# Feed-forward tail and per-layer-embedding phase: earlier operand loads, interleaved first down-projection block, deferred gate epilogue, and work moved to the Pool engine

A Trainium2 kernel in raw Bass for eight cores, reviewed for correctness before it was run.

## The reference

~~~python
import jax, jax.numpy as jnp
from jax import lax
import numpy as np
D_MODEL = 2048
BATCH = 4
SEQ = 2048
DEPTH = 1
D_MIX = D_MODEL
D_CONV = D_MIX // 2
D_MLSTM = D_MIX - D_CONV
N_MLSTM_HEADS = 4
DV_HEAD = D_MLSTM // N_MLSTM_HEADS
DQK_HEAD = DV_HEAD // 2
D_QK = N_MLSTM_HEADS * DQK_HEAD
CONV_WIDTH = 3
CHUNK = 64
D_FF = 5632
D_PLE = 256
EPS = 1e-6
D_IN_PROJ = 3 * D_CONV + 2 * D_QK + 2 * D_MLSTM + 2 * N_MLSTM_HEADS
kernel_name = "hymba_style_shortconv_mlstm_convffn_ple"
def rmsnorm(x, g):
    xf = x.astype(jnp.float32)
    y = xf * lax.rsqrt(jnp.mean(xf * xf, axis=-1, keepdims=True) + EPS)
    return (y * g.astype(jnp.float32)).astype(x.dtype)
def causal_dwconv3(u, w):
    S = u.shape[1]
    up = jnp.pad(u, ((0, 0), (CONV_WIDTH - 1, 0), (0, 0)))
    y = up[:, 0:S] * w[0]
    for j in range(1, CONV_WIDTH):
        y = y + up[:, j:j + S] * w[j]
    return y
def mlstm_chunkwise(q, k, v, ig, fg):
    Bn, H, S, dk = q.shape
    dv = v.shape[-1]
    nc = S // CHUNK
    def to_chunks(a):
        a = a.astype(jnp.float32).reshape((Bn, H, nc, CHUNK) + a.shape[3:])
        return jnp.moveaxis(a, 2, 0)
    logf = jax.nn.log_sigmoid(fg.astype(jnp.float32))
    logi = ig.astype(jnp.float32)
    xs = (to_chunks(q), to_chunks(k), to_chunks(v), to_chunks(logf), to_chunks(logi))
    causal = jnp.tril(jnp.ones((CHUNK, CHUNK), dtype=bool))
    def step(carry, xs_c):
        C, n, m = carry
        qb, kb, vb, lf, li = xs_c
        b = jnp.cumsum(lf, axis=-1)
        dlog = b[..., :, None] - b[..., None, :] + li[..., None, :]
        dlog = jnp.where(causal, dlog, -jnp.inf)
        inter = b + m[..., None]
        m_t = jnp.maximum(inter, jnp.max(dlog, axis=-1))
        dw = jnp.exp(dlog - m_t[..., None])
        a_inter = jnp.exp(inter - m_t)
        s = jnp.einsum('bhtd,bhsd->bhts', qb, kb) * dw
        num = (a_inter[..., None] * jnp.einsum('bhvd,bhtd->bhtv', C, qb)
               + jnp.einsum('bhts,bhsv->bhtv', s, vb))
        den = a_inter * jnp.einsum('bhd,bhtd->bht', n, qb) + jnp.sum(s, axis=-1)
        den = jnp.maximum(jnp.abs(den), jnp.exp(-m_t))
        h = num / den[..., None]
        b_tot = b[..., -1]
        wlog = b_tot[..., None] - b + li
        m_new = jnp.maximum(b_tot + m, jnp.max(wlog, axis=-1))
        a_prev = jnp.exp(b_tot + m - m_new)
        w = jnp.exp(wlog - m_new[..., None])
        C_new = a_prev[..., None, None] * C + jnp.einsum('bhs,bhsv,bhsd->bhvd', w, vb, kb)
        n_new = a_prev[..., None] * n + jnp.einsum('bhs,bhsd->bhd', w, kb)
        return (C_new, n_new, m_new), h
    init = (jnp.zeros((Bn, H, dv, dk), jnp.float32),
            jnp.zeros((Bn, H, dk), jnp.float32),
            jnp.zeros((Bn, H), jnp.float32))
    _, hs = lax.scan(step, init, xs)
    return jnp.moveaxis(hs, 0, 2).reshape(Bn, H, S, dv)
def hybrid_mixer(h, w_in, b_igate, b_fgate, short_conv_w, mh_norm_g, w_out):
    Bn, S, _ = h.shape
    proj = h @ w_in
    idx = np.cumsum([D_CONV, D_CONV, D_CONV, D_QK, D_QK, D_MLSTM, D_MLSTM, N_MLSTM_HEADS]).tolist()
    gb, gc, u, q, k, v, o, ig, fg = jnp.split(proj, idx, axis=-1)
    y_conv = gb * causal_dwconv3(gc * u, short_conv_w)
    def heads(a, d):
        return a.reshape(Bn, S, N_MLSTM_HEADS, d).transpose(0, 2, 1, 3)
    qh = heads(q, DQK_HEAD) * (DQK_HEAD ** -0.5)
    kh = heads(k, DQK_HEAD)
    vh = heads(v, DV_HEAD)
    igh = (ig.astype(jnp.float32) + b_igate.astype(jnp.float32)).transpose(0, 2, 1)
    fgh = (fg.astype(jnp.float32) + b_fgate.astype(jnp.float32)).transpose(0, 2, 1)
    hm = mlstm_chunkwise(qh, kh, vh, igh, fgh).transpose(0, 2, 1, 3)
    hm = hm * lax.rsqrt(jnp.mean(hm * hm, axis=-1, keepdims=True) + EPS)
    hm = hm.reshape(Bn, S, D_MLSTM) * mh_norm_g.astype(jnp.float32)
    y_m = (jax.nn.sigmoid(o.astype(jnp.float32)) * hm).astype(h.dtype)
    return jnp.concatenate([y_conv, y_m], axis=-1) @ w_out
def conv_ffn(h, w_up, ffn_conv_w, ffn_conv_b, w_down):
    up = causal_dwconv3(h @ w_up, ffn_conv_w) + ffn_conv_b
    g, u = jnp.split(up, 2, axis=-1)
    return (jax.nn.silu(g) * u) @ w_down
def setup_inputs(seed: int = 0) -> dict:
    key = jax.random.key(seed)
    ks = jax.random.split(key, 20)
    f32 = jnp.float32
    nrm = lambda k, shape, s: jax.random.normal(k, shape, f32) * s
    H = N_MLSTM_HEADS
    return {
        "x": nrm(ks[0], (BATCH, SEQ, D_MODEL), 1.0),
        "p": nrm(ks[1], (DEPTH, BATCH, SEQ, D_PLE), 1.0),
        "norm_mix_g": 1.0 + nrm(ks[2], (DEPTH, D_MODEL), 0.1),
        "w_in": nrm(ks[3], (DEPTH, D_MODEL, D_IN_PROJ), D_MODEL ** -0.5),
        "b_igate": nrm(ks[4], (DEPTH, H), 0.1) - 1.0,
        "b_fgate": nrm(ks[5], (DEPTH, H), 0.5) + 3.0,
        "short_conv_w": nrm(ks[6], (DEPTH, CONV_WIDTH, D_CONV), CONV_WIDTH ** -0.5),
        "mh_norm_g": 1.0 + nrm(ks[7], (DEPTH, D_MLSTM), 0.1),
        "w_out": nrm(ks[8], (DEPTH, D_MIX, D_MODEL), D_MIX ** -0.5),
        "norm_ffn_g": 1.0 + nrm(ks[9], (DEPTH, D_MODEL), 0.1),
        "w_up": nrm(ks[10], (DEPTH, D_MODEL, 2 * D_FF), D_MODEL ** -0.5),
        "ffn_conv_w": nrm(ks[11], (DEPTH, CONV_WIDTH, 2 * D_FF), CONV_WIDTH ** -0.5),
        "ffn_conv_b": nrm(ks[12], (DEPTH, 2 * D_FF), 0.01),
        "w_down": nrm(ks[13], (DEPTH, D_FF, D_MODEL), D_FF ** -0.5),
        "norm_ple_g": 1.0 + nrm(ks[14], (DEPTH, D_MODEL), 0.1),
        "w_ple_gate": nrm(ks[15], (DEPTH, D_MODEL, D_MODEL), D_MODEL ** -0.5),
        "w_ple_proj": nrm(ks[16], (DEPTH, D_PLE, D_MODEL), D_PLE ** -0.5),
        "final_norm_g": 1.0 + nrm(ks[17], (D_MODEL,), 0.1),
    }
def reference(x, p, norm_mix_g, w_in, b_igate, b_fgate, short_conv_w, mh_norm_g, w_out,
              norm_ffn_g, w_up, ffn_conv_w, ffn_conv_b, w_down, norm_ple_g, w_ple_gate,
              w_ple_proj, final_norm_g):
    for i in range(DEPTH):
        h = rmsnorm(x, norm_mix_g[i])
        x = x + hybrid_mixer(h, w_in[i], b_igate[i], b_fgate[i], short_conv_w[i],
                             mh_norm_g[i], w_out[i])
        h = rmsnorm(x, norm_ffn_g[i])
        x = x + conv_ffn(h, w_up[i], ffn_conv_w[i], ffn_conv_b[i], w_down[i])
        h = rmsnorm(x, norm_ple_g[i])
        gate = jax.nn.sigmoid((h @ w_ple_gate[i]).astype(jnp.float32)).astype(x.dtype)
        x = x + gate * (p[i] @ w_ple_proj[i])
    return rmsnorm(x, final_norm_g)
~~~

## The kernel before

This version passed the check below.

Parts that the change does not touch are left out, as marked.

~~~python
import contextlib
import numpy as np
import concourse.bass as bass
import concourse.mybir as mybir
from concourse.bass_utils import run_bass_kernel_spmd
F32 = mybir.dt.float32
BF16 = mybir.dt.bfloat16
AF = mybir.ActivationFunctionType
ALU = mybir.AluOpType
EPS = 1e-6
NS = 4
N_DMA_SEMS = 8
C_G1, C_G2, C_G3, C_GF = 0, 16, 32, 48
C_SCW = 64
C_FCW = 88
C_FCB = 352
C_BIF = 440
C_GMH = 448
C_TRI = 1472
C_ONE = 1600
C_IDN = 1728
NCST = 1856
# ... lines 23 to 39 left out
ENGS = ("pe", "act", "dve", "pool", "sp")
class Prog:
    def __init__(self, nc):
        self.nc = nc
        self.ops = {e: [] for e in ENGS}
    def op(self, eng, fn, reads=(), writes=(), dma=False):
        o = Op(eng, fn, dma)
        deps = []
# ... lines 48 to 74 left out
        return o
    def alias(self, new, olds):
        for r in olds:
            for d in ([r.writer] if r.writer is not None else []) + list(r.readers.values()) + r.rdma:
                new.rdma.append(d)
    def emit(self):
        nc = self.nc
        with contextlib.ExitStack() as st:
            esem = {e: st.enter_context(nc.semaphore("s_" + e)) for e in ENGS}
            dsem = {e: [st.enter_context(nc.semaphore("d_%s%d" % (e, i))) for i in range(N_DMA_SEMS)]
                    for e in ("sp", "act", "pool")}
            for e in ENGS:
                cnt = 0
# ... lines 88 to 98 left out
            def run(e, eng):
                seen = {}
                nd = 0
                for o in self.ops[e]:
                    waits = {}
                    for d in o.deps:
                        k = id(d.sem)
                        if k not in waits or waits[k][1] < d.val:
                            waits[k] = (d.sem, d.val)
                    if o.is_dma:
                        if nd >= N_DMA_SEMS:
                            k = id(o.sem)
                            v = o.val - 16
                            if k not in waits or waits[k][1] < v:
                                waits[k] = (o.sem, v)
                        nd += 1
# ... lines 115 to 125 left out
            def _(eng):
                run("pe", eng)
            @block.scalar
            def _(eng):
# ... lines 130 to 134 left out
            def _(eng):
                run("pool", eng)
            @block.sync
            def _(eng):
                run("sp", eng)
def build_nc(debug=()):
    nc = bass.Bass("TRN2", target_bir_lowering=False)
    dt_in = lambda n, s: nc.dram_tensor(n, s, F32, kind="ExternalInput").ap()
# ... lines 143 to 153 left out
    outT = nc.dram_tensor("outT", [2048, 1024], F32, kind="ExternalOutput").ap()
    dbg_out = {}
    for name, shape in debug:
        dbg_out[name] = nc.dram_tensor("dbg_" + name, list(shape), F32, kind="ExternalOutput").ap()
    kview = lambda w: w.rearrange("(k p) n -> p k n", p=128)
    w_ppv, pTv, outTv = map(kview, (w_pp, pT, outT))
    blk = lambda wb, cb, kc=16: wb[cb].rearrange("p (k n) -> p k n", k=kc)
    slab_off = {}
    _o = 0
# ... lines 163 to 167 left out
    P = Prog(nc)
    sb = nc.alloc_sbuf_tensor
    cst = sb("cst_sb", [128, NCST], F32)
    cbf = sb("cbf", [128, 256], BF16)
    ones_bf = cbf[:, 0:128]
    ident_bf = cbf[:, 128:256]
    wsl = sb("wsl", [128, NS, 4096], BF16)
    hT = sb("hT", [128, 16, 1152], BF16)
    arena = sb("arena", [128, 16416], F32)
    yTt = sb("yT", [128, 16416], BF16)
    NE = 7296
    regE = sb("regE", [128, NE], F32)
    psA = nc.alloc_psum_tensor("psA", [128, 3, 512], F32)
    psB = nc.alloc_psum_tensor("psB", [128, 3, 512], F32)
    psC = nc.alloc_psum_tensor("psC", [128, 512], F32)
    psD = nc.alloc_psum_tensor("psD", [128, 1024], BF16)
    RpsA = [Res("psA%d" % i) for i in range(3)]
    RpsB = [Res("psB%d" % i) for i in range(3)]
    RpsC = Res("psC")
    RpsD = Res("psD")
    RpsDh = [Res("psDh0"), Res("psDh1")]
    banksA = [(psA[:, i, :], RpsA[i]) for i in range(3)]
    banksB = [(psB[:, i, :], RpsB[i]) for i in range(3)]
    pools = {"tm": banksA + banksB, "fm": [(psA, RpsA), (psB, RpsB)], "tmi": 0, "fmi": 0}
    def set_pools(tm, fm):
        pools["tm"] = tm
        pools["fm"] = fm
    Rcst = Res("cst")
    Rcbf = Res("cbf")
    RhT = [Res("hT%d" % k) for k in range(16)]
    ar_bf = arena[:, :].bitcast(BF16)
    slab = [arena[:, 0:4096].rearrange("p (k n) -> p k n", k=16),
            arena[:, 4096:8192].rearrange("p (k n) -> p k n", k=16)]
    Rslab = [Res("slab0"), Res("slab1")]
    slab_p = [arena[:, 2048 * i:2048 * (i + 1)].rearrange("p (k n) -> p k n", k=16) for i in range(4)]
    Rslab_p = [Res("slabp%d" % i) for i in range(4)]
    k_tm = ar_bf[:, 0:4608].rearrange("p (t n) -> p t n", t=9)
    vw = ar_bf[:, 4608:13824].rearrange("p (t h n) -> p t h n", t=9, h=4)
    kT = ar_bf[:, 13824:18432].rearrange("p (h n) -> p h n", h=4)
    qT = ar_bf[:, 18432:23040].rearrange("p (h n) -> p h n", h=4)
    og = ar_bf[:, 23040:32256].rearrange("p (t n) -> p t n", t=9)
    k_tm_p = ar_bf[:, 18432:22016].rearrange("p (t n) -> p t n", t=7)
    vw_p = ar_bf[:, 22016:29184].rearrange("p (t h n) -> p t h n", t=7, h=4)
    RqT = [Res("qT%d" % h) for h in range(4)]
    RkT = [Res("kT%d" % h) for h in range(4)]
    Rk_tm = [Res("k_tm%d" % t) for t in range(9)]
    Rvw = [Res("vw%d" % t) for t in range(9)]
    Rog = [Res("og%d" % t) for t in range(9)]
    Rk_tm_p = [Res("k_tm_p%d" % t) for t in range(7)]
    Rvw_p = [Res("vw_p%d" % t) for t in range(7)]
    resAB = Rk_tm + Rvw + RkT
    resC = RqT + Rog
    resCp = Rk_tm_p + Rvw_p
    xres = arena[:, 0:16416].rearrange("p (k n) -> p k n", k=16)
    Rxres = [Res("xres%d" % k) for k in range(16)]
    yT = yTt[:, :].rearrange("p (k n) -> p k n", k=16)
    RyT = [Res("yT%d" % k) for k in range(16)]
    hTp = yTt[:, 0:16 * 896].rearrange("p (k n) -> p k n", k=16)
    RhTp = [Res("hTp%d" % k) for k in range(16)]
    aT = yTt[:, 0:16 * 1024].rearrange("p (k n) -> p k n", k=16)
    RaT = [Res("aT%d" % k) for k in range(16)]
    ppw = yTt[:, 0:4096].rearrange("p (k n) -> p k n", k=2)
    Rppw = Res("ppw")
    pTb = yTt[:, 4096:6144].rearrange("p (k n) -> p k n", k=2)
    RpTb = Res("pTb")
    e_bf = regE[:, :].bitcast(BF16)
    E32 = regE[:, 0:1024].rearrange("p (h n) -> p h n", h=4)
    Cbf = e_bf[:, 2048:3072].rearrange("p (h n) -> p h n", h=4)
    Sm = e_bf[:, 3072:3584].rearrange("p (h n) -> p h n", h=4)
    ym = e_bf[:, 3584:4608]
    junk = regE[:, 2304:2560]
    so = [2560]
    def small(n):
        v = regE[:, so[0]:so[0] + n]
        so[0] += n
        return v
    class GateSet:
        def __init__(self, T, tag):
            self.T = T
            r3 = lambda v: v.rearrange("p (t n) -> p t n", t=T)
            self.gates = r3(small(8 * T))
            self.etmp = r3(small(4 * T))
            self.nlf = r3(small(4 * T))
            self.arg = r3(small(4 * T))
            self.wp = r3(small(4 * T))
            self.ebt = r3(small(4 * T))
            self.ebs = r3(small(4 * T))
            o = so[0]
            self.wpb = e_bf[:, 2 * o:2 * o + 4 * T].rearrange("p (t n) -> p t n", t=T)
            so[0] += 2 * T
            mk = lambda n: Res(n + tag)
            self.Rgates, self.Retmp, self.Rnlf, self.Rarg = mk("gates"), mk("etmp"), mk("nlf"), mk("arg")
            self.Rwp, self.Rwpb, self.Rebt, self.Rebs = mk("wp"), mk("wpb"), mk("ebt"), mk("ebs")
        def all_res(self):
            return [self.Rgates, self.Retmp, self.Rnlf, self.Rarg, self.Rwp, self.Rwpb, self.Rebt, self.Rebs]
    Gp = GateSet(7, "_p")
    Gx = GateSet(9, "_x")
    En = small(4)
    d1 = small(4); d2 = small(4); d3 = small(4); rec = small(4); cc = small(4)
    ss = small(4); t1 = small(4); t2 = small(4); lnr = small(4); rr = small(4); rowsc = small(4)
    nbf = e_bf[:, 2 * so[0]:2 * so[0] + 4]; so[0] += 2
    rs_col = small(8)
    Rrs_col = Res("rs_col")
    rs = small(512)
    assert so[0] <= 4100
    RE32 = [Res("E32_%d" % h) for h in range(4)]
    RCbf = [Res("Cbf_%d" % h) for h in range(4)]
    RSm = Res("Sm"); Rym = Res("ym"); Rjunk = Res("junk")
    REn = Res("En"); Rnbf = Res("nbf")
# ... lines 277 to 289 left out
    Rupu = [Res("upu0"), Res("upu1")]
    rs2 = regE[:, 4140:5166]
    acc = regE[:, 5166:6192]
    tmpq = regE[:, 6192:7218]
    unr = [acc, tmpq]
    Rrs2 = Res("rs2"); Racc = Res("acc"); Rtmpq = Res("tmpq")
    Runr = [Res("unr0"), Res("unr1")]
    sgt = [regE[:, 0:512], regE[:, 512:1024]]
    ppt = [regE[:, 1024:1536], regE[:, 1536:2048]]
    Rsgt = [Res("sgt0"), Res("sgt1")]
    Rppt = [Res("ppt0"), Res("ppt1")]
    cs = lambda off, n=1: cst[:, off:off + n]
    triM = cst[:, C_TRI:C_TRI + 128]
    onesF = cst[:, C_ONE:C_ONE + 128]
# ... lines 304 to 306 left out
    def wget(i):
        while wstate["issued"] < min(i + NS, len(wq)):
            j = wstate["issued"]
            src, kc, ncol = wq[j]
            dst = wsl[:, j % NS, 0:kc * ncol].rearrange("p (k n) -> p k n", k=kc)
            o = P.op("pool", lambda e, dst=dst, src=src: e.dma_start(out=dst, in_=src),
                     writes=[Rslot[j % NS]], dma=True)
            if j < NS and wstate.get("gate") is not None:
                g = wstate["gate"]
                g.signal = True
                o.deps.append(g)
            wstate["issued"] += 1
        src, kc, ncol = wq[i]
        return wsl[:, i % NS, 0:kc * ncol].rearrange("p (k n) -> p k n", k=kc), Rslot[i % NS]
    tasks = []
    def task(src, kc, ncol, fn):
        tasks.append(("w", (src, kc, ncol), fn))
    def call(fn):
        tasks.append(("c", None, fn))
    def run_tasks():
        for t in tasks:
            if t[0] == "w":
                wq.append(t[1])
        n = 0
        for t in tasks:
            if t[0] == "w":
                slot, rs_ = wget(n)
                n += 1
                t[2](slot, rs_)
            else:
                t[2]()
    def tap(name, ap, reads):
        if name in dbg_out:
            P.op("pool", lambda e: e.dma_start(out=dbg_out[name], in_=ap), reads=reads, writes=[Res("dbg")], dma=True)
    def rstd_from_psum(ps_ap, out_rs, Rps, Rout, div):
        P.op("act", lambda e: e.activation(out=out_rs, in_=ps_ap, func=AF.Ln, bias=EPS, scale=1.0 / div),
             reads=[Rps], writes=[Rout])
        P.op("act", lambda e: e.activation(out=out_rs, in_=out_rs, func=AF.Exp, scale=-0.5),
             reads=[Rout], writes=[Rout])
    def norm_slab(c0, s, n, goff, dst, Rdst, W=256):
        w = min(W, n - s * W)
        if W == 256:
            sl = slab[s % 2][:, :, 0:w]
            Rs = Rslab[s % 2]
        else:
            sl = slab_p[s % 4][:, :, 0:w]
            Rs = Rslab_p[s % 4]
        so_, _w = slab_off[(c0, s)]
        assert _w == w
        o = P.op("sp", lambda e: e.dma_start(out=sl, in_=xsl[:, so_:so_ + 16 * w].rearrange("p (k n) -> p k n", k=16)),
                 writes=[Rs], dma=True)
        if c0 == 0 and s == 3:
            wstate["gate"] = o
        sq = sqd[:, :, 0:w]
        P.op("act", lambda e: e.activation(out=sq, in_=sl, func=AF.Square), reads=[Rs], writes=[Rsqd])
        for k in range(16):
            P.op("pe", lambda e, k=k: e.matmul(psC[:, 0:w], lhsT=ones_bf, rhs=sqd[:, k, 0:w], start=(k == 0), stop=(k == 15)),
                 reads=[Rsqd, Rcbf], writes=[RpsC])
        rstd_from_psum(psC[:, 0:w], rs[:, 0:w], RpsC, Rrs, 2048.0)
        for k in range(16):
            if True:
                P.op("dve", lambda e, k=k: e.scalar_tensor_tensor(
                    out=dst[:, k, s * W:s * W + w], in0=sl[:, k, :], scalar=cs(goff + k), in1=rs[:, 0:w],
                    op0=ALU.mult, op1=ALU.mult), reads=[Rs, Rrs, Rcst], writes=[Rdst[k]])
            else:
                Rk = Res("slabk")
                P.op("pool", lambda e, k=k: e.tensor_scalar(out=sl[:, k, :], in0=sl[:, k, :], scalar1=cs(goff + k), scalar2=None, op0=ALU.mult),
                     reads=[Rs, Rcst], writes=[Rk])
                P.op("pool", lambda e, k=k: e.tensor_tensor(out=dst[:, k, s * 256:s * 256 + w], in0=sl[:, k, :], in1=rs[:, 0:w], op=ALU.mult),
                     reads=[Rs, Rk, Rrs], writes=[Rdst[k]])
    def prefix_slab(s):
# ... lines 378 to 380 left out
        o = P.op("sp", lambda e: e.dma_start(out=sl, in_=xsl[:, so_:so_ + 16 * 128].rearrange("p (k n) -> p k n", k=16)),
                 writes=[Rs], dma=True)
        if s == 3:
            wstate["gate"] = o
# ... lines 385 to 391 left out
    def prefix_rs():
        P.op("act", lambda e: e.activation(out=rs_col[:, 0:7], in_=psC[:, 64:71], func=AF.Ln, bias=EPS, scale=1.0 / 2048.0),
             reads=[RpsC], writes=[Rrs_col])
        P.op("act", lambda e: e.activation(out=rs_col[:, 0:7], in_=rs_col[:, 0:7], func=AF.Exp, scale=-0.5),
             reads=[Rrs_col], writes=[Rrs_col])
    def sumsq_hook(f, col0, w, first):
        if first:
            P.op("act", lambda e: e.activation(out=acc[:, 0:w], in_=xres[:, f, col0:col0 + w], func=AF.Square),
# ... lines 400 to 405 left out
    def next_bank():
# ... lines 407 to 409 left out
        return b
    def next_group():
        fm = pools["fm"]
        g = fm[pools["fmi"] % len(fm)]
        pools["fmi"] += 1
        return g
    def tok_major_proj(slot, Rs, src, Rsrc, tile_list, ncol, evac):
        for t in tile_list:
# ... lines 418 to 422 left out
            evac(t, ps[:, 0:ncol], Rp)
    def feat_major_proj(slot, Rs, j, src, Rsrc, kc, col_slices, Rsrc_fn=None, k_outer=False):
        ps, Rb = next_group()
        if k_outer:
# ... lines 427 to 437 left out
    def gate_math(G):
        T = G.T
# ... lines 440 to 458 left out
    def if_task(G, src, Rsrc, rsc=None):
        T = G.T
# ... lines 461 to 478 left out
    def v_task(G, src, Rsrc, vwb, Rvwb, h, rsc=None):
        def consume(slot, Rs):
            def evac(t, ps, Rp):
                if rsc is None:
                    P.op("dve", lambda e: e.tensor_scalar(out=vwb[:, t, h, :], in0=ps, scalar1=G.wp[:, t, h:h + 1], scalar2=None,
# ... lines 484 to 490 left out
    def k_task(G, src, Rsrc, kb, Rkb, j, with_kT, rsc=None):
        def consume(slot, Rs):
            def evac(t, ps, Rp):
                if rsc is None:
                    P.op("act", lambda e: e.activation(out=kb[:, t, 256 * j:256 * (j + 1)], in_=ps, func=AF.Copy),
# ... lines 496 to 520 left out
    def o_task(j):
        def consume(slot, Rs):
            def evac(t, ps, Rp):
                P.op("act", lambda e: e.activation(out=junk[:, 0:256], in_=ps, func=AF.Sigmoid), reads=[Rp], writes=[Rjunk])
                P.op("dve", lambda e: e.tensor_tensor(out=og[:, t, 256 * j:256 * (j + 1)], in0=junk[:, 0:256],
# ... lines 526 to 537 left out
    def mlstm_part1(G, T):
# ... lines 539 to 555 left out
        S = Rsm
# ... lines 557 to 653 left out
    def setup():
        P.op("sp", lambda e: e.dma_start(out=cst[:, :], in_=cst_d[:, :]), writes=[Rcst], dma=True)
        P.op("dve", lambda e: e.tensor_copy(out=cbf[:, 0:128], in_=cst[:, C_ONE:C_ONE + 128]), reads=[Rcst], writes=[Rcbf])
        P.op("dve", lambda e: e.tensor_copy(out=cbf[:, 128:256], in_=cst[:, C_IDN:C_IDN + 128]), reads=[Rcst], writes=[Rcbf])
    call(setup)
    for s in range(7):
        call(lambda s=s: prefix_slab(s))
    call(prefix_rs)
    def ext_norm_alias():
        for r in Rslab:
            P.alias(r, Rslab_p)
    call(ext_norm_alias)
    ext_slabs = [lambda s=s: norm_slab(896, s, 1152, C_G1, hT, RhT) for s in range(5)]
    if_task(Gp, hTp, RhTp, rs_col)
    for h in range(4):
        v_task(Gp, hTp, RhTp, vw_p, Rvw_p, h, rs_col)
        call(ext_slabs[h])
    k_task(Gp, hTp, RhTp, k_tm_p, Rk_tm_p, 0, False, rs_col)
    call(ext_slabs[4])
    k_task(Gp, hTp, RhTp, k_tm_p, Rk_tm_p, 1, False, rs_col)
    call(lambda: tap("hT", hT[:, 0, 0:1152], RhT))
    def phase_c_begin():
        for r in resAB:
            P.alias(r, Rslab)
        set_pools(banksB, [(psB, RpsB)])
    call(phase_c_begin)
    sweep = [lambda T=T: mlstm_update(Gp, T, k_tm_p, Rk_tm_p, vw_p, Rvw_p, T == 6) for T in range(7)]
    call(sweep[0])
    if_task(Gx, hT, RhT)
    for h in range(4):
        call(sweep[1 + h])
        v_task(Gx, hT, RhT, vw, Rvw, h)
    for j in range(2):
        call(sweep[5 + j])
        k_task(Gx, hT, RhT, k_tm, Rk_tm, j, True)
    def phase_d_begin():
        for r in resC:
            P.alias(r, resCp)
        set_pools(banksA + banksB, [(psA, RpsA), (psB, RpsB)])
    call(phase_d_begin)
    for j in range(2):
        q_task(j)
    for j in range(4):
        o_task(j)
    def phase_e_begin():
        for r in conv_res:
            P.alias(r, [Rsqd])
        for r in RyT:
            P.alias(r, RhTp)
        set_pools(banksB, [(psB, RpsB)])
    call(phase_e_begin)
    conv_list = []
    for b in range(4):
        conv_list += [("gc", b), ("u", b), ("gb", b)]
    ci = 0
    for T in range(9):
        call(lambda T=T: mlstm_part1(Gx, T))
        second = conv_task(conv_list[ci][0], conv_list[ci][1], True); ci += 1
        if T < 8:
            call(lambda T=T: mlstm_update(Gx, T, k_tm, Rk_tm, vw, Rvw, True))
        call(lambda T=T: mlstm_transposes(T))
        call(second)
        if T < 3:
            conv_task(conv_list[ci][0], conv_list[ci][1], False); ci += 1
    assert ci == 12
    call(lambda: tap("yT", yTt[:, 0:16416], RyT))
    def xreload():
        set_pools(banksA + banksB, [(psA, RpsA), (psB, RpsB)])
        for k in range(16):
            P.alias(Rxres[k], resAB + resC + Rslab)
        for k4 in range(4):
            P.op("sp", lambda e, k4=k4: e.dma_start(out=xres[:, 4 * k4:4 * k4 + 4, :],
                                                    in_=xr[:, 4104 * k4:4104 * (k4 + 1)].rearrange("p (k n) -> p k n", k=4)),
                 writes=Rxres[4 * k4:4 * k4 + 4], dma=True)
        for r in (Racc, Rtmpq, Rrs2):
            P.alias(r, conv_res + mlstm_small_res)
    call(xreload)
    x_slices = [(342 * s, 342) for s in range(3)]
    own_slices = [(0, 512), (512, 512)]
    three = lambda v: v.rearrange("p (s n) -> p s n", s=3)
    two = lambda v: v.rearrange("p (s n) -> p s n", s=2)
    Rrs2s = [Res("rs2s%d" % si) for si in range(3)]
    Rtl = Res("tbl")
    def table_preload():
        P.op("act", lambda e: e.activation(out=regE[:, 4110:4111], in_=cst[:, C_ONE:C_ONE + 1], func=AF.Ln), reads=[Rcst], writes=[Rtl])
    def pre_scale(f, col0, w, goff):
        P.op("act", lambda e: e.activation(out=hT[:, f, 0:w], in_=xres[:, f, col0:col0 + w], func=AF.Identity, scale=cs(goff + f)),
             reads=[Rxres[f], Rcst], writes=[RhT[f]])
    def sumsq_finish(slices, Rout):
        for si, (s0, w) in enumerate(slices):
            P.op("pe", lambda e, s0=s0, w=w: e.matmul(psC[:, 0:w], lhsT=onesF, rhs=acc[:, s0:s0 + w], start=True, stop=True),
                 reads=[Racc, Rcst], writes=[RpsC])
            rstd_from_psum(psC[:, 0:w], rs2[:, s0:s0 + w], RpsC, Rout[si], 2048.0)
    def wout_task(b):
        def consume(slot, Rs):
            if b == 0:
                table_preload()
            for j in range(2):
                f = 2 * b + j
                ps, Rb = feat_major_proj(slot, Rs, j, yT, RyT, 16, x_slices)
                P.op("dve", lambda e, ps=ps, f=f: e.tensor_tensor(out=three(xres[:, f, :]), in0=ps[:, :, 0:342],
                                                                  in1=three(xres[:, f, :]), op=ALU.add),
                     reads=Rb + [Rxres[f]], writes=[Rxres[f]])
                pre_scale(f, 0, 1026, C_G2)
                sumsq_hook(f, 0, 1026, f == 0)
        task(blk(w_out_b, b), 16, 256, consume)
    for b in range(8):
        wout_task(b)
    def ffn_begin():
        tap("x1", arena[:, 0:16416], Rxres)
        for si in range(3):
            P.alias(Rrs2s[si], [Rrs2])
        for r in RaT:
            P.alias(r, RyT)
        for r in Rupg + Rupu:
            P.alias(r, conv_res + mlstm_small_res)
    call(ffn_begin)
    groups = [(0, 16), (16, 16), (32, 12)]
    ust = {"n": 0}
    def conv_evac(ps, Rb, dst, Rdst, cidx):
        w0, w1, w2 = (cs(C_FCW + 3 * cidx + i) for i in range(3))
        u = unr[ust["n"] % 2]
        Ru = Runr[ust["n"] % 2]
        if ust["n"] == 0:
            sumsq_finish(x_slices, Rrs2s)
            P.alias(Runr[0], [Racc])
            P.alias(Runr[1], [Rtmpq])
        ust["n"] += 1
        P.op("dve", lambda e: e.tensor_tensor(out=three(u), in0=ps[:, :, 0:342], in1=three(rs2), op=ALU.mult),
             reads=Rb + Rrs2s, writes=[Ru])
        P.op("act", lambda e: e.activation(out=dst, in_=u[:, 2:1026], func=AF.Identity, bias=cs(C_FCB + cidx), scale=w2),
             reads=[Ru, Rcst], writes=[Rdst])
        P.op("dve", lambda e: e.scalar_tensor_tensor(out=dst, in0=u[:, 1:1025], scalar=w1, in1=dst, op0=ALU.mult, op1=ALU.add),
             reads=[Ru, Rdst, Rcst], writes=[Rdst])
        P.op("dve", lambda e: e.scalar_tensor_tensor(out=dst, in0=u[:, 0:1024], scalar=w0, in1=dst, op0=ALU.mult, op1=ALU.add),
             reads=[Ru, Rdst, Rcst], writes=[Rdst])
    def ffg_task(jj):
        def consume(slot, Rs):
            for j in range(2):
                c = 2 * jj + j
                ps, Rb = feat_major_proj(slot, Rs, j, hT, RhT, 16, x_slices)
                conv_evac(ps, Rb, upg[j], Rupg[j], c)
                P.op("act", lambda e, j=j: e.activation(out=upg[j], in_=upg[j], func=AF.Silu),
                     reads=[Rupg[j]], writes=[Rupg[j]])
        task(blk(w_up_b, jj), 16, 256, consume)
    def ffu_task(jj, g0):
        def consume(slot, Rs):
            for j in range(2):
                c = 2 * jj + j
                ps, Rb = feat_major_proj(slot, Rs, j, hT, RhT, 16, x_slices)
                conv_evac(ps, Rb, upu[j], Rupu[j], 44 + c)
                P.op("dve", lambda e, j=j, c=c: e.tensor_tensor(out=aT[:, c - g0, :], in0=upg[j], in1=upu[j], op=ALU.mult),
                     reads=[Rupg[j], Rupu[j]], writes=[RaT[c - g0]])
        task(blk(w_up_b, 22 + jj), 16, 256, consume)
    def wdown_task(g0, gn, cb, last):
        def consume(slot, Rs):
            if last and cb == 0:
                table_preload()
                P.alias(Racc, Runr)
                P.alias(Rtmpq, Runr)
            for j in range(2):
                f = 2 * cb + j
                ps, Rb = feat_major_proj(slot, Rs, j, aT, RaT[0:gn], gn, own_slices, k_outer=(cb == 0 and j == 0))
                P.op("dve", lambda e, ps=ps, f=f: e.tensor_tensor(out=two(xres[:, f, 2:1026]), in0=ps[:, 0:2, 0:512],
                                                                  in1=two(xres[:, f, 2:1026]), op=ALU.add),
                     reads=Rb[0:2] + [Rxres[f]], writes=[Rxres[f]])
                if last:
                    pre_scale(f, 2, 1024, C_G3)
                    sumsq_hook(f, 2, 1024, f == 0)
        task(blk(w_down_b, cb, 44)[:, g0:g0 + gn, :], gn, 256, consume)
    for gi, (g0, gn) in enumerate(groups):
        for jj in range(g0 // 2, (g0 + gn) // 2):
            ffg_task(jj)
            ffu_task(jj, g0)
        for cb in range(8):
            wdown_task(g0, gn, cb, gi == len(groups) - 1)
    Rx2 = [[Res("x2_%d_%d" % (f, sl_)) for sl_ in range(2)] for f in range(16)]
    Racc2 = [Res("acc2_0"), Res("acc2_1")]
    Rrs3 = [Res("rs3_0"), Res("rs3_1")]
    Rrsf = [Res("rsf_0"), Res("rsf_1")]
    def ple_begin():
        tap("x2", arena[:, 0:16416], Rxres)
        P.alias(Rppw, RaT)
        P.alias(RpTb, RaT)
        P.op("pool", lambda e: e.dma_start(out=ppw, in_=w_ppv[:, :, :]), writes=[Rppw], dma=True)
        P.op("pool", lambda e: e.dma_start(out=pTb, in_=pTv[:, :, :]), writes=[RpTb], dma=True)
        for r in Rsgt + Rppt:
            P.alias(r, Rupg + Rupu)
        for f in range(16):
            for sl_ in range(2):
                P.alias(Rx2[f][sl_], [Rxres[f]])
        for sl_ in range(2):
            P.alias(Rrs3[sl_], Rrs2s)
    call(ple_begin)
    pairs = [((psA[:, 0, :], RpsA[0]), (psA[:, 1, :], RpsA[1])),
             ((psA[:, 2, :], RpsA[2]), (psB[:, 0, :], RpsB[0])),
             ((psB[:, 1, :], RpsB[1]), (psB[:, 2, :], RpsB[2]))]
    pr = {"i": 0}
    def pg_task(b, s):
        def consume(slot, Rs):
            for j in range(2):
                f = 2 * b + j
                (pg_, Rg), (pp_, Rp) = pairs[pr["i"] % 3]
                bi = pr["i"] % 2
                pr["i"] += 1
                xs = xres[:, f, 2 + 512 * s:2 + 512 * (s + 1)]
                for k in range(16):
                    P.op("pe", lambda e, k=k, pg_=pg_, j=j: e.matmul(pg_[:, 0:512], lhsT=slot[:, k, j * 128:(j + 1) * 128],
                                                                     rhs=hT[:, k, 512 * s:512 * (s + 1)], start=(k == 0), stop=(k == 15)),
                         reads=[Rs, RhT[k]], writes=[Rg])
                for k in range(2):
                    P.op("pe", lambda e, k=k, pp_=pp_, f=f: e.matmul(pp_[:, 0:512], lhsT=ppw[:, k, f * 128:(f + 1) * 128],
                                                                     rhs=pTb[:, k, 512 * s:512 * (s + 1)], start=(k == 0), stop=(k == 1)),
                         reads=[Rppw, RpTb], writes=[Rp])
                if pr["i"] == 1:
                    sumsq_finish(own_slices, Rrs3)
                    for sl_ in range(2):
                        P.alias(Racc2[sl_], [Racc])
                P.op("dve", lambda e, pg_=pg_, bi=bi: e.tensor_tensor(out=sgt[bi], in0=pg_[:, 0:512], in1=rs2[:, 512 * s:512 * (s + 1)], op=ALU.mult),
                     reads=[Rg, Rrs3[s]], writes=[Rsgt[bi]])
                P.op("act", lambda e, bi=bi: e.activation(out=sgt[bi], in_=sgt[bi], func=AF.Sigmoid), reads=[Rsgt[bi]], writes=[Rsgt[bi]])
                P.op("dve", lambda e, pp_=pp_, bi=bi: e.tensor_tensor(out=ppt[bi], in0=pp_[:, 0:512], in1=sgt[bi], op=ALU.mult),
                     reads=[Rp, Rsgt[bi]], writes=[Rppt[bi]])
                P.op("dve", lambda e, bi=bi, xs=xs: e.tensor_tensor(out=xs, in0=xs, in1=ppt[bi], op=ALU.add),
                     reads=[Rppt[bi], Rx2[f][s]], writes=[Rx2[f][s]])
                a_ = acc[:, 512 * s:512 * (s + 1)]
                if f == 0:
                    P.op("act", lambda e, xs=xs, a_=a_: e.activation(out=a_, in_=xs, func=AF.Square), reads=[Rx2[f][s]], writes=[Racc2[s]])
                else:
                    P.op("act", lambda e, xs=xs: e.activation(out=tmpq[:, 0:512], in_=xs, func=AF.Square), reads=[Rx2[f][s]], writes=[Rtmpq])
                    P.op("dve", lambda e, a_=a_: e.tensor_tensor(out=a_, in0=a_, in1=tmpq[:, 0:512], op=ALU.add),
                         reads=[Racc2[s], Rtmpq], writes=[Racc2[s]])
        task(blk(w_pg_b, b), 16, 256, consume)
    def final_rs(s):
        P.op("pe", lambda e: e.matmul(psC[:, 0:512], lhsT=onesF, rhs=acc[:, 512 * s:512 * (s + 1)], start=True, stop=True),
             reads=[Racc2[s], Rcst], writes=[RpsC])
        P.alias(Rrsf[s], [Rrs3[s]])
        rstd_from_psum(psC[:, 0:512], rs2[:, 512 * s:512 * (s + 1)], RpsC, Rrsf[s], 2048.0)
    def final_ops(s, ks):
        for k in ks:
            xs = xres[:, k, 2 + 512 * s:2 + 512 * (s + 1)]
            P.op("dve", lambda e, k=k, xs=xs: e.scalar_tensor_tensor(out=xs, in0=xs, scalar=cs(C_GF + k), in1=rs2[:, 512 * s:512 * (s + 1)],
                                                                      op0=ALU.mult, op1=ALU.mult),
                 reads=[Rx2[k][s], Rrsf[s], Rcst], writes=[Rx2[k][s]])
            P.op("sp", lambda e, k=k, xs=xs: e.dma_start(out=outTv[:, k, 512 * s:512 * (s + 1)], in_=xs),
                 reads=[Rx2[k][s]], writes=[Res("o")], dma=True)
    for b in range(8):
        pg_task(b, 0)
    early = [[], [0, 1], [2, 3], [4, 5], [6, 7], [8, 9], [10, 11, 12], [13, 14, 15]]
    for b in range(8):
        pg_task(b, 1)
        if b == 0:
            call(lambda: final_rs(0))
        call(lambda b=b: final_ops(0, early[b]))
    call(table_preload)
    call(lambda: final_rs(1))
    call(lambda: final_ops(1, range(16)))
    def finish():
        Rfin = Res("fin")
        for o in P.ops["sp"]:
            if o.is_dma:
                Rfin.rdma.append(o)
        P.op("sp", lambda e: e.nop(), writes=[Rfin])
    call(finish)
    run_tasks()
    P.emit()
    return nc
def _consts(norm_mix_g, norm_ffn_g, norm_ple_g, final_norm_g, short_conv_w, ffn_conv_w, ffn_conv_b,
            b_igate, b_fgate, mh_norm_g):
    c = np.zeros((128, NCST), np.float32)
    pc = lambda v: np.ascontiguousarray(np.asarray(v, np.float32).reshape(-1, 128).T)
    c[:, C_G1:C_G1 + 16] = pc(norm_mix_g)
    c[:, C_G2:C_G2 + 16] = pc(norm_ffn_g)
    c[:, C_G3:C_G3 + 16] = pc(norm_ple_g)
    c[:, C_GF:C_GF + 16] = pc(final_norm_g)
    scw = np.asarray(short_conv_w, np.float32).reshape(3, 8, 128)
    c[:, C_SCW:C_SCW + 24] = scw.transpose(2, 1, 0).reshape(128, 24)
    fcw = np.asarray(ffn_conv_w, np.float32).reshape(3, 88, 128)
    c[:, C_FCW:C_FCW + 264] = fcw.transpose(2, 1, 0).reshape(128, 264)
    c[:, C_FCB:C_FCB + 88] = pc(ffn_conv_b)
    c[:, C_BIF:C_BIF + 4] = np.asarray(b_igate, np.float32).reshape(1, 4)
    c[:, C_BIF + 4:C_BIF + 8] = np.asarray(b_fgate, np.float32).reshape(1, 4)
    c[:, C_GMH:C_GMH + 1024] = np.asarray(mh_norm_g, np.float32).reshape(1, 1024)
    c[:, C_TRI:C_TRI + 128] = np.triu(np.ones((128, 128), np.float32))
    c[:, C_ONE:C_ONE + 128] = 1.0
    c[:, C_IDN:C_IDN + 128] = np.eye(128, dtype=np.float32)
    return c
def make_in_maps(x, p, norm_mix_g, w_in, b_igate, b_fgate, short_conv_w, mh_norm_g, w_out,
                 norm_ffn_g, w_up, ffn_conv_w, ffn_conv_b, w_down, norm_ple_g, w_pg, w_pp, final_norm_g):
    x = np.asarray(x, np.float32)
    p = np.asarray(p, np.float32)
    cst = _consts(norm_mix_g[0], norm_ffn_g[0], norm_ple_g[0], final_norm_g, short_conv_w[0], ffn_conv_w[0],
                  ffn_conv_b[0], b_igate[0], b_fgate[0], mh_norm_g[0])
    def blocked(w, nb):
        w = np.asarray(w, np.float32)
        kc = w.shape[0] // 128
        return np.ascontiguousarray(w.reshape(kc, 128, nb, 256).transpose(2, 1, 0, 3)).reshape(nb, 128, kc * 256)
    w_in0 = np.asarray(w_in[0], np.float32)
    shared = {
        "w_in_b": blocked(w_in0[:, 0:6144], 24),
        "w_if": np.ascontiguousarray(w_in0[:, 6144:6152].reshape(16, 128, 8).transpose(1, 0, 2)).reshape(128, 128),
        "w_out_b": blocked(w_out[0], 8),
# ... lines 956 to 962 left out
    for c in range(8):
# ... lines 964 to 972 left out
        for (c0_, n_, W_) in ((0, 896, 128), (896, 1152, 256)):
            for s_ in range((n_ + W_ - 1) // W_):
                w_ = min(W_, n_ - W_ * s_)
                a0 = c0_ + W_ * s_
                parts.append(x4[:, :, a0:a0 + w_].transpose(1, 0, 2).reshape(128, 16 * w_))
        m["xsl"] = np.ascontiguousarray(np.concatenate(parts, axis=1))
        m["xr"] = np.ascontiguousarray(x4[:, :, 1022:2048].transpose(1, 0, 2)).reshape(128, 16 * 1026)
        m["pT"] = pT
        maps.append(m)
    return maps
def kernel(x, p, norm_mix_g, w_in, b_igate, b_fgate, short_conv_w, mh_norm_g, w_out,
           norm_ffn_g, w_up, ffn_conv_w, ffn_conv_b, w_down, norm_ple_g, w_ple_gate,
# ... lines 985 to 991 left out
    for c in range(8):
        b, half = c // 2, c % 2
        out[b, half * 1024:(half + 1) * 1024, :] = res.results[c]["outT"].T
    return out
~~~

## The change

The change shortens the end of the kernel. The projection weights and the `p` operand are loaded before the last down-projection instead of after it, using the part of `yT` that the 12-chunk group leaves free and a small new buffer. The first down-projection block interleaves both output halves over `k`, so that TensorE can start as each `aT` chunk appears. In the gate phase, the second half of each epilogue is issued one step late so that VectorE does not stall on the sigmoid. The running sum of squares and some of the final scaling move to Pool and ScalarE.

~~~diff
--- before.py
+++ after.py
@@ -225,11 +225,11 @@
     hTp = yTt[:, 0:16 * 896].rearrange("p (k n) -> p k n", k=16)
     RhTp = [Res("hTp%d" % k) for k in range(16)]
     aT = yTt[:, 0:16 * 1024].rearrange("p (k n) -> p k n", k=16)
     RaT = [Res("aT%d" % k) for k in range(16)]
-    ppw = yTt[:, 0:4096].rearrange("p (k n) -> p k n", k=2)
+    ppw = yTt[:, 12288:16384].rearrange("p (k n) -> p k n", k=2)
     Rppw = Res("ppw")
-    pTb = yTt[:, 4096:6144].rearrange("p (k n) -> p k n", k=2)
+    pTb = sb("pTb", [128, 2048], BF16)[:, :].rearrange("p (k n) -> p k n", k=2)
     RpTb = Res("pTb")
     e_bf = regE[:, :].bitcast(BF16)
     E32 = regE[:, 0:1024].rearrange("p (h n) -> p h n", h=4)
     Cbf = e_bf[:, 2048:3072].rearrange("p (h n) -> p h n", h=4)
@@ -804,40 +804,56 @@
                 conv_evac(ps, Rb, upu[j], Rupu[j], 44 + c)
                 P.op("dve", lambda e, j=j, c=c: e.tensor_tensor(out=aT[:, c - g0, :], in0=upg[j], in1=upu[j], op=ALU.mult),
                      reads=[Rupg[j], Rupu[j]], writes=[RaT[c - g0]])
         task(blk(w_up_b, 22 + jj), 16, 256, consume)
+    def wdown_evac(f, ps, Rb, last):
+        P.op("dve", lambda e: e.tensor_tensor(out=two(xres[:, f, 2:1026]), in0=ps[:, 0:2, 0:512],
+                                              in1=two(xres[:, f, 2:1026]), op=ALU.add),
+             reads=Rb[0:2] + [Rxres[f]], writes=[Rxres[f]])
+        if last:
+            pre_scale(f, 2, 1024, C_G3)
+            sumsq_hook(f, 2, 1024, f == 0)
     def wdown_task(g0, gn, cb, last):
         def consume(slot, Rs):
             if last and cb == 0:
                 table_preload()
                 P.alias(Racc, Runr)
                 P.alias(Rtmpq, Runr)
-            for j in range(2):
-                f = 2 * cb + j
-                ps, Rb = feat_major_proj(slot, Rs, j, aT, RaT[0:gn], gn, own_slices, k_outer=(cb == 0 and j == 0))
-                P.op("dve", lambda e, ps=ps, f=f: e.tensor_tensor(out=two(xres[:, f, 2:1026]), in0=ps[:, 0:2, 0:512],
-                                                                  in1=two(xres[:, f, 2:1026]), op=ALU.add),
-                     reads=Rb[0:2] + [Rxres[f]], writes=[Rxres[f]])
-                if last:
-                    pre_scale(f, 2, 1024, C_G3)
-                    sumsq_hook(f, 2, 1024, f == 0)
+            if cb == 0:
+                grp = [next_group(), next_group()]
+                for k in range(gn):
+                    for j in range(2):
+                        for si, (c0, w) in enumerate(own_slices):
+                            P.op("pe", lambda e, k=k, j=j, si=si, c0=c0, w=w: e.matmul(
+                                grp[j][0][:, si, 0:w], lhsT=slot[:, k, j * 128:(j + 1) * 128], rhs=aT[:, k, c0:c0 + w],
+                                start=(k == 0), stop=(k == gn - 1)),
+                                 reads=[Rs, RaT[k]], writes=[grp[j][1][si]])
+                for j in range(2):
+                    wdown_evac(j, grp[j][0], grp[j][1], last)
+            else:
+                for j in range(2):
+                    f = 2 * cb + j
+                    ps, Rb = feat_major_proj(slot, Rs, j, aT, RaT[0:gn], gn, own_slices)
+                    wdown_evac(f, ps, Rb, last)
         task(blk(w_down_b, cb, 44)[:, g0:g0 + gn, :], gn, 256, consume)
+    def ple_loads():
+        P.alias(Rppw, RaT[12:16])
+        P.op("pool", lambda e: e.dma_start(out=ppw, in_=w_ppv[:, :, :]), writes=[Rppw], dma=True)
+        P.op("pool", lambda e: e.dma_start(out=pTb, in_=pTv[:, :, :]), writes=[RpTb], dma=True)
     for gi, (g0, gn) in enumerate(groups):
         for jj in range(g0 // 2, (g0 + gn) // 2):
             ffg_task(jj)
             ffu_task(jj, g0)
+        if gi == len(groups) - 1:
+            call(ple_loads)
         for cb in range(8):
             wdown_task(g0, gn, cb, gi == len(groups) - 1)
     Rx2 = [[Res("x2_%d_%d" % (f, sl_)) for sl_ in range(2)] for f in range(16)]
     Racc2 = [Res("acc2_0"), Res("acc2_1")]
     Rrs3 = [Res("rs3_0"), Res("rs3_1")]
     Rrsf = [Res("rsf_0"), Res("rsf_1")]
     def ple_begin():
         tap("x2", arena[:, 0:16416], Rxres)
-        P.alias(Rppw, RaT)
-        P.alias(RpTb, RaT)
-        P.op("pool", lambda e: e.dma_start(out=ppw, in_=w_ppv[:, :, :]), writes=[Rppw], dma=True)
-        P.op("pool", lambda e: e.dma_start(out=pTb, in_=pTv[:, :, :]), writes=[RpTb], dma=True)
         for r in Rsgt + Rppt:
             P.alias(r, Rupg + Rupu)
         for f in range(16):
             for sl_ in range(2):
@@ -848,16 +864,34 @@
     pairs = [((psA[:, 0, :], RpsA[0]), (psA[:, 1, :], RpsA[1])),
              ((psA[:, 2, :], RpsA[2]), (psB[:, 0, :], RpsB[0])),
              ((psB[:, 1, :], RpsB[1]), (psB[:, 2, :], RpsB[2]))]
     pr = {"i": 0}
+    tq = [tmpq[:, 0:512], tmpq[:, 512:1024]]
+    Rtq = [Res("tq0"), Res("tq1")]
+    late = []
+    def ple_rest():
+        if not late:
+            return
+        f, s, bi, pp_, Rp = late.pop()
+        xs = xres[:, f, 2 + 512 * s:2 + 512 * (s + 1)]
+        P.op("dve", lambda e: e.tensor_tensor(out=ppt[bi], in0=pp_[:, 0:512], in1=sgt[bi], op=ALU.mult),
+             reads=[Rp, Rsgt[bi]], writes=[Rppt[bi]])
+        P.op("dve", lambda e: e.tensor_tensor(out=xs, in0=xs, in1=ppt[bi], op=ALU.add),
+             reads=[Rppt[bi], Rx2[f][s]], writes=[Rx2[f][s]])
+        a_ = acc[:, 512 * s:512 * (s + 1)]
+        if f == 0:
+            P.op("act", lambda e: e.activation(out=a_, in_=xs, func=AF.Square), reads=[Rx2[f][s]], writes=[Racc2[s]])
+        else:
+            P.op("act", lambda e: e.activation(out=tq[bi], in_=xs, func=AF.Square), reads=[Rx2[f][s]], writes=[Rtq[bi]])
+            P.op("pool", lambda e: e.tensor_tensor(out=a_, in0=a_, in1=tq[bi], op=ALU.add),
+                 reads=[Racc2[s], Rtq[bi]], writes=[Racc2[s]])
     def pg_task(b, s):
         def consume(slot, Rs):
             for j in range(2):
                 f = 2 * b + j
                 (pg_, Rg), (pp_, Rp) = pairs[pr["i"] % 3]
                 bi = pr["i"] % 2
                 pr["i"] += 1
-                xs = xres[:, f, 2 + 512 * s:2 + 512 * (s + 1)]
                 for k in range(16):
                     P.op("pe", lambda e, k=k, pg_=pg_, j=j: e.matmul(pg_[:, 0:512], lhsT=slot[:, k, j * 128:(j + 1) * 128],
                                                                      rhs=hT[:, k, 512 * s:512 * (s + 1)], start=(k == 0), stop=(k == 15)),
                          reads=[Rs, RhT[k]], writes=[Rg])
@@ -868,34 +902,32 @@
                 if pr["i"] == 1:
                     sumsq_finish(own_slices, Rrs3)
                     for sl_ in range(2):
                         P.alias(Racc2[sl_], [Racc])
+                        P.alias(Rtq[sl_], [Rtmpq])
                 P.op("dve", lambda e, pg_=pg_, bi=bi: e.tensor_tensor(out=sgt[bi], in0=pg_[:, 0:512], in1=rs2[:, 512 * s:512 * (s + 1)], op=ALU.mult),
                      reads=[Rg, Rrs3[s]], writes=[Rsgt[bi]])
                 P.op("act", lambda e, bi=bi: e.activation(out=sgt[bi], in_=sgt[bi], func=AF.Sigmoid), reads=[Rsgt[bi]], writes=[Rsgt[bi]])
-                P.op("dve", lambda e, pp_=pp_, bi=bi: e.tensor_tensor(out=ppt[bi], in0=pp_[:, 0:512], in1=sgt[bi], op=ALU.mult),
-                     reads=[Rp, Rsgt[bi]], writes=[Rppt[bi]])
-                P.op("dve", lambda e, bi=bi, xs=xs: e.tensor_tensor(out=xs, in0=xs, in1=ppt[bi], op=ALU.add),
-                     reads=[Rppt[bi], Rx2[f][s]], writes=[Rx2[f][s]])
-                a_ = acc[:, 512 * s:512 * (s + 1)]
-                if f == 0:
-                    P.op("act", lambda e, xs=xs, a_=a_: e.activation(out=a_, in_=xs, func=AF.Square), reads=[Rx2[f][s]], writes=[Racc2[s]])
-                else:
-                    P.op("act", lambda e, xs=xs: e.activation(out=tmpq[:, 0:512], in_=xs, func=AF.Square), reads=[Rx2[f][s]], writes=[Rtmpq])
-                    P.op("dve", lambda e, a_=a_: e.tensor_tensor(out=a_, in0=a_, in1=tmpq[:, 0:512], op=ALU.add),
-                         reads=[Racc2[s], Rtmpq], writes=[Racc2[s]])
+                ple_rest()
+                late.append((f, s, bi, pp_, Rp))
         task(blk(w_pg_b, b), 16, 256, consume)
     def final_rs(s):
         P.op("pe", lambda e: e.matmul(psC[:, 0:512], lhsT=onesF, rhs=acc[:, 512 * s:512 * (s + 1)], start=True, stop=True),
              reads=[Racc2[s], Rcst], writes=[RpsC])
         P.alias(Rrsf[s], [Rrs3[s]])
         rstd_from_psum(psC[:, 0:512], rs2[:, 512 * s:512 * (s + 1)], RpsC, Rrsf[s], 2048.0)
-    def final_ops(s, ks):
+    def final_ops(s, ks, pool_ks=()):
         for k in ks:
             xs = xres[:, k, 2 + 512 * s:2 + 512 * (s + 1)]
-            P.op("dve", lambda e, k=k, xs=xs: e.scalar_tensor_tensor(out=xs, in0=xs, scalar=cs(C_GF + k), in1=rs2[:, 512 * s:512 * (s + 1)],
-                                                                      op0=ALU.mult, op1=ALU.mult),
-                 reads=[Rx2[k][s], Rrsf[s], Rcst], writes=[Rx2[k][s]])
+            if k in pool_ks:
+                P.op("pool", lambda e, xs=xs: e.tensor_tensor(out=xs, in0=xs, in1=rs2[:, 512 * s:512 * (s + 1)], op=ALU.mult),
+                     reads=[Rx2[k][s], Rrsf[s]], writes=[Rx2[k][s]])
+                P.op("act", lambda e, k=k, xs=xs: e.activation(out=xs, in_=xs, func=AF.Identity, scale=cs(C_GF + k)),
+                     reads=[Rx2[k][s], Rcst], writes=[Rx2[k][s]])
+            else:
+                P.op("dve", lambda e, k=k, xs=xs: e.scalar_tensor_tensor(out=xs, in0=xs, scalar=cs(C_GF + k), in1=rs2[:, 512 * s:512 * (s + 1)],
+                                                                         op0=ALU.mult, op1=ALU.mult),
+                     reads=[Rx2[k][s], Rrsf[s], Rcst], writes=[Rx2[k][s]])
             P.op("sp", lambda e, k=k, xs=xs: e.dma_start(out=outTv[:, k, 512 * s:512 * (s + 1)], in_=xs),
                  reads=[Rx2[k][s]], writes=[Res("o")], dma=True)
     for b in range(8):
         pg_task(b, 0)
@@ -904,11 +936,12 @@
         pg_task(b, 1)
         if b == 0:
             call(lambda: final_rs(0))
         call(lambda b=b: final_ops(0, early[b]))
+    call(ple_rest)
     call(table_preload)
     call(lambda: final_rs(1))
-    call(lambda: final_ops(1, range(16)))
+    call(lambda: final_ops(1, range(16), (2, 5, 8, 11, 14)))
     def finish():
         Rfin = Res("fin")
         for o in P.ops["sp"]:
             if o.is_dma:
~~~

## The check

The check is the build for the chip, then a run in the instruction-level simulator with its race detector on. The run must end, and the outputs must be finite and agree with the reference within bounds. The ways it can end:

A. it passes
B. a data race: two accesses to the same memory (SBUF, PSUM or DRAM) that nothing orders, a PSUM bank conflict among them
C. a semaphore race: a wait that different increments can meet, or an increment or clear that is not ordered with a wait and can change what the wait sees
D. deadlock or hang: instructions wait on each other for ever, whether the build finds the cycle, the simulator stops, or the run times out
E. NaN or inf turns up in an output or on the way
F. wrong values: finite, but they differ from the reference by more than the check allows
G. a read of memory that was never written or still holds another tile's data, or an access out of bounds
H. the build refuses the kernel: no space, an operand or instruction that the hardware rules do not allow, or a check of the builder such as low-precision accumulation
I. the chip stops the program with an error

## The review, before the run

The greatest risk lies in memory that now has a new lifetime, then in the delayed epilogue, then in the Pool work.

**`ppw` in `yTt[:, 12288:16384]`.**
- This is `aT` chunks 12 to 15, since 12·1024 = 12288.
- `ple_loads` runs after the last `ffu_task` of group (32, 12). That group writes `RaT[c - g0]` for 0 to 11 only, and its down-projection reads `k < 12`.
- The last users of chunks 12 to 15 are group 1's down-projection matmuls. They are already emitted, and `P.alias(Rppw, RaT[12:16])` hands them to the DMA.
- Dropping the alias to all of `RaT` is therefore sound.

**`pTb` as a new allocation.**
- Bytes per partition: cst 7424, cbf 512, wsl 32768, hT 36864, arena 65664, yT 32832, regE 29184. The sum is 205248.
- Adding 4096 gives 209344. The Trainium skill's SBUF page leaves about 208 KiB, or 212992, so it fits with about 3.6 KB spare.
- An allocation in the lines left out could use that up. However, `sqd`, `upg` and `upu` carry aliases to `regE` tenants, so they appear to be views.
- Nobody used these bytes before. The load fills all 2·1024 elements, and the matmuls read `RpTb`.

**Interleaved `cb == 0` block.**
- Two `next_group()` calls return `psA` and `psB`, because `xreload` set both.
- The four open accumulations sit in four different 2 KiB banks. By the skill's PSUM page a start clears only its own bank, so interleaving over `k` is safe.
- `start=(k == 0)` and `stop=(k == gn - 1)` hold for each bank. The lambda binds its loop variables, and `grp` and `slot` belong to one `consume` call.
- Evacuation through `wdown_evac` has the same reads and writes as before.

**Deferred `ple_rest`.**
- Item i is finished after item i+1's matmuls and sigmoid are emitted, and before item i+2's.
- Its `pp_` bank is next written by item i+3 (`pairs[i % 3]`), and its `sgt[bi]` by item i+2. Both come later and wait on the recorded reads.
- `late` never holds more than one entry, and values are unpacked into locals, so no closure goes stale.
- Item (15, 0) is drained in `pg_task(0, 1)` at j = 0, before `final_rs(0)`. Item (15, 1) is drained by `call(ple_rest)` before `final_rs(1)`. Both sums are complete.
- `early[b]` touches only s = 0 tiles, while the pending item is s = 1.
- `rs2[:, 0:512]` is overwritten after every s = 0 gate read, through `P.alias(Rrsf[s], [Rrs3[s]])`.

**`tq` and `acc`.**
- `tq` covers columns 0 to 1023 of a 1026-wide `tmpq`. Each half is aliased from `Rtmpq` before its first write.
- `Racc2` is aliased after `sumsq_finish` has emitted its reads of `acc`.
- The f == 0 Square initialises each half, so nothing is read unwritten.

**Pool work.**
- The adds and multiplies touch SBUF only. The Square, the Pool add and the final matmul are linked by `Rtq` and `Racc2`.
- Successive adds to `acc` keep the same partitions, so no Pool core reads another core's output.
- In `final_ops`, Pool multiply, ACT Identity and the SP store chain through `Rx2[k][s]`.

**Deadlock and counts.**
- Every dependency names an op emitted earlier, and each engine runs in emission order. New Pool waits between weight loads therefore cannot close a cycle.
- The DMA semaphore rotation waits on `o.val - 16` whatever the order of loads.

**Numerics.** The final scale rounds twice in fp32, and the sums keep their order. Both effects are negligible.

The least trusted place is Pool's same-engine chain `a_ += tq[bi]`, because the code in `Prog.op` that decides on same-engine waits is not shown. VectorE ran the same chain and passed. SBUF space comes next.

A 86%, B 5%, C 1%, D 2%, E 1%, F 2%, G 1%, H 2%, I 0%.

Forecast: A

## The result

The version passed the check. It also gave the right result on a Trainium2 chip.

## An earlier try

An earlier version of this change gave wrong values:

~~~text
output 0 (4, 2048, 2048): relative error 2.544e-01 (under 2e-2 is asked for); farthest at (0, 1522, 18): 0.6176538467407227 for -2.544576406478882
~~~

From that version to this one:

~~~diff
--- before.py
+++ after.py
@@ -923,18 +923,20 @@
                      reads=[Rx2[k][s], Rrsf[s]], writes=[Rx2[k][s]])
                 P.op("act", lambda e, k=k, xs=xs: e.activation(out=xs, in_=xs, func=AF.Identity, scale=cs(C_GF + k)),
                      reads=[Rx2[k][s], Rcst], writes=[Rx2[k][s]])
             else:
                 P.op("dve", lambda e, k=k, xs=xs: e.scalar_tensor_tensor(out=xs, in0=xs, scalar=cs(C_GF + k), in1=rs2[:, 512 * s:512 * (s + 1)],
                                                                          op0=ALU.mult, op1=ALU.mult),
                      reads=[Rx2[k][s], Rrsf[s], Rcst], writes=[Rx2[k][s]])
             P.op("sp", lambda e, k=k, xs=xs: e.dma_start(out=outTv[:, k, 512 * s:512 * (s + 1)], in_=xs),
                  reads=[Rx2[k][s]], writes=[Res("o")], dma=True)
+    for b in range(8):
+        pg_task(b, 0)
     early = [[], [0, 1], [2, 3], [4, 5], [6, 7], [8, 9], [10, 11, 12], [13, 14, 15]]
     for b in range(8):
         pg_task(b, 1)
         if b == 0:
             call(lambda: final_rs(0))
         call(lambda b=b: final_ops(0, early[b]))
     call(ple_rest)
     call(table_preload)
     call(lambda: final_rs(1))
~~~

## Which parts matter

Each of these was run through the same check:

- the change without its part at lines 229 to 231 (from `ppw = yTt[:, 0:4096].rearrange("p (k n) -> p k n", k=2)`) of the kernel before: failed with a data race ("RaceCondition: Single-core race (core 0) / READ(yT) without proper synchronization with prior op WRITE(yT) that updates d_pool7 to 208, but this READ only waited on d_pool7 >= 192. The prior op is SDMA packets on SWDGE queue 0 (qPoolDynamic) engines 0,1,2,3,4,5,6,7,8,9,10,11,12,13,14,15 (#103 on engine 0). / Prior Instruction I-15761 :  PL DMACopy out=[dt.bfloat16@yT_set:[[16416, 128], [2048, 2], [1, 2048]]] in=[dt.float32@w_pp_set:[[2048, 128], [262144, 2], [1, 2048]]] queue=qPoolDynamic mode=Copy oob_is_err=True cce_op=AluOpType.bypass single_packet=Fa")
- the change without its part at lines 828 to 839 (from `for cb in range(8):`) of the kernel before: passed the check

## Why

**The early load depends on the operand move.** `call(ple_loads)` now comes after the last group's up-projections and before its eight `wdown_task` calls. Those calls read `aT` chunks 0 to 11, which are columns 0 to 12287 of `yTt`. `ppw = yTt[:, 12288:16384]` is chunks 12 to 15, and the last group, `(32, 12)`, neither writes nor reads them. `pTb` has bytes of its own.

The first left-out run decides this point. With the old addresses restored and the early load kept, `ppw` lies on chunks 0 to 3 and `pTb` starts at chunk 4. The detector reported "READ(yT) without proper synchronization with prior op WRITE(yT) that updates d_pool7 to 208, but this READ only waited on d_pool7 >= 192".

The number identifies the place:
- If each task call queues one weight block, 100 blocks precede the last down-projection.
- `wget(99)` has then issued blocks 0 to 102, so the `w_pp` load is DMA 103, as the message says ("#103").
- 103 = 12·8 + 7, so it is the thirteenth use of `d_pool7`, and 13·16 = 208.

The part of the message that is printed does not name the reader. The matmul on `aT` fits, because it reads `RaT[k]` and knows nothing of `Rppw`.

The second left-out run keeps the new addresses but loads late, from `ple_begin`, and it passed. The new place passed with the load at either time, while the early load raced at the old place.

**What orders `ppw` against older tenants.** `P.alias(Rppw, RaT[12:16])` passes the group-1 accesses of those chunks to the DMA. Without that line the load's own records would name none of those accesses, and its order after group 1's matmuls would rest on the waits of the weight loads ahead of it on the Pool queue (not run). A last group of more than 12 chunks would bring back the conflict (not run).

**The interleaved `cb == 0` block.** `grp = [next_group(), next_group()]` needs two distinct groups. `xreload` restored `[(psA, RpsA), (psB, RpsB)]`, so four accumulations sit in four banks. Under the earlier single-group setting both calls would return `psB`, and the two output halves would share banks (not run).

**The deferred epilogue.** Item i is finished in step i+1. `sgt[bi]` is rewritten in step i+2 and the `pp_` bank in step i+3. `call(ple_rest)` drains the last item before `final_rs(1)`. Dropping that call would leave feature block 15 of the second half without its gate product (not run).

**The earlier try.** It lacked `for b in range(8): pg_task(b, 0)`. No gate product was added to any core's first 512 tokens, and `final_rs(0)` summed whatever `acc` still held from before the gate phase. The farthest element, row 1522, is local row 1522 − 1024 = 498, inside that half. The values stayed finite, and the failure shown is a value error, not a race. Work that is missing need not leave anything unordered.

**Not settled.** The interleaving, the deferred epilogue and the Pool work were not taken out one by one. The moves of `ppw` and `pTb` were reverted together, and only the `w_pp` load is named. The dependency code inside `Prog.op` is left out, and no timing is shown, so the size of any gain is unknown.

## On a chip

The Trainium skill's GPSIMD page says that program order is no barrier between the Q7 cores. Here each add keeps to the same partitions, so no Pool core reads what another Pool core wrote. The run on a Trainium2 chip gave the right result, which leaves no doubt about this version's values in that run.

## The review in hindsight

The forecast was right. The deciding step was the first one: `ppw` is chunks 12 to 15, the last group "writes `RaT[c - g0]` for 0 to 11 only, and its down-projection reads `k < 12`". The left-out run confirms that this address is what keeps the early load safe.

The ranking at the end was weaker. It named Pool's chain `a_ += tq[bi]` and then SBUF space as least trusted. No run shown failed at either, and the printed allocations, 209344 bytes per partition, fitted. The shown failures lie elsewhere: the load's address and time, and the loop that emits the s = 0 half.

The review relied on that loop when it said that item (15, 0) is drained in `pg_task(0, 1)`, but did not quote `for b in range(8): pg_task(b, 0)` as present. It was present, so no conclusion changed.

## What to carry to other kernels

When a load is moved earlier into a shared buffer, list every tenant still to be written or read between the new and the old place, and check the address ranges in elements. The early load here raced at the old address, and the new address passed with the load at either time. After an edit that rearranges a phase, also check that every loop that emits work is still there: a missing half gave finite wrong values. Converting the worst element's index to a local tile position can show which half to look at.
